# A change to a kernel

A Trainium2 kernel in raw Bass. Each change is traced through the code before it is run; then its result is given, and at the end why.

## The inputs

From the reference program:

~~~python
D_MODEL = 1024
BATCH = 1
SEQ = 512
DEPTH = 1
HEAD_DIM = 64
A_GROUPS = ((128, 1), (512, 4), (2048, 16))
A_HEADS = 4
B_Q_HEADS = 8
B_KV_HEADS = 2
B_GROUP = B_Q_HEADS // B_KV_HEADS
B_WINDOW = 128
C_HEADS = 4
X_HEADS = 4
MEM_LEN = 256
D_FF = -(-8 * D_MODEL // (3 * 256)) * 256
NUM_BUCKETS = 32
MAX_DISTANCE = 2048
BLOCK = 128
N_A_BIAS = len(A_GROUPS) * A_HEADS
N_BIAS_HEADS = N_A_BIAS + B_Q_HEADS
FGATE_BIAS = 3.0
NEG_INF = -1e30
LN_EPS = 1e-5
ALPHA = (2 * DEPTH) ** 0.25
BETA = (8 * DEPTH) ** -0.25
IN_SPLITS = (
    len(A_GROUPS) * A_HEADS * HEAD_DIM,
    len(A_GROUPS) * A_HEADS * HEAD_DIM,
    len(A_GROUPS) * A_HEADS * HEAD_DIM,
    B_Q_HEADS * HEAD_DIM,
    B_KV_HEADS * HEAD_DIM,
    B_KV_HEADS * HEAD_DIM,
    C_HEADS * HEAD_DIM,
    C_HEADS * HEAD_DIM,
    C_HEADS * HEAD_DIM,
    C_HEADS,
    3 * D_MODEL,
)
IN_WIDTH = sum(IN_SPLITS)
SPLIT_POINTS = [int(p) for p in np.cumsum(IN_SPLITS)[:-1]]
~~~

The reference program's inputs, by name, type and shape:

~~~text
x: float32 [1, 512, 1024]
mem: float32 [1, 256, 1024]
w_in: float32 [1, 1024, 6916]
b_in: float32 [1, 6916]
attn_sinks: float32 [1, 8]
w_branch_a: float32 [1, 256, 1024]
w_branch_b: float32 [1, 512, 1024]
w_branch_c: float32 [1, 256, 1024]
w_mix_out: float32 [1, 1024, 1024]
ln1_g: float32 [1, 1024]
ln1_b: float32 [1, 1024]
w_xq: float32 [1, 1024, 256]
w_xkv: float32 [1, 1024, 512]
w_xo: float32 [1, 256, 1024]
ln2_g: float32 [1, 1024]
ln2_b: float32 [1, 1024]
w_ffn_in: float32 [1, 1024, 5632]
w_ffn_out: float32 [1, 2816, 1024]
ln3_g: float32 [1, 1024]
ln3_b: float32 [1, 1024]
rel_bias: float32 [32, 20]
~~~

## The kernel

This version passes the check below. Parts that the changes do not touch are left out, as marked.

~~~python
from contextlib import ExitStack
import numpy as np
import concourse.bass as bass
from concourse import mybir
from concourse.alu_op_type import AluOpType as ALU
F32 = mybir.dt.float32
F32R = mybir.dt.float32r
BF16 = mybir.dt.bfloat16
ACT = mybir.ActivationFunctionType
P = 128
D = 1024
SEQ = 512
# ... lines 13 to 16 left out
N_AH, N_G = 4, 3
# ... lines 18 to 69 left out
PG = 31
PM = PG + 8
# ... lines 72 to 81 left out
FRONT = ([("piece", 18), ("scores", 0), ("piece", 19), ("scores", 1), ("piece", 20), ("scores", 2), ("piece", 21),
          ("scores", 3), ("piece", 22), ("piece", 23), ("piece", 24), ("forward", 0), ("piece", 25), ("piece", 26),
# ... lines 84 to 123 left out
    order += [("P1", -1), ("P4", -2), ("P3", -2), ("P6", -1), ("P5", -1), ("P7", -1), ("P2", -1), ("P4", -1), ("P3", -1)]
    for i in range(1, N_PAIR):
        for n in range(3 * i - 3, 3 * i):
            inner = n > 3 * i - 3
            order.append(("P1", n))
            if inner:
                order.append(("P4", n - 1))
            order.append(("P5", n))
            if inner:
                order.append(("P3", n - 1))
            order += [("P6", n), ("P2", n), ("P7", n)]
        n = 3 * i - 1
        order += [("K0", 2 * i), ("K4", 2 * i), ("P4", n), ("P3", n), ("K0", 2 * i + 1), ("K4", 2 * i + 1)]
    return order
GATE_OP = {key: m for m, key in enumerate(gate_products_in_order())}
N_GATE_OPS = len(GATE_OP)
N_GATE_BLOCK = 3 * (N_PAIR - 1)
GATE_HALVES = (N_HEAD_BLOCK // 2 + (N_GATE_BLOCK + 1) // 2, N_HEAD_BLOCK // 2 + N_GATE_BLOCK // 2)
def out_op(kind, k):
    return N_DEEP * OUT_PRODUCTS.index(kind) + k
def counted(p):
    if p >= PO + T_FIRST:
        return p - 2 * N_BLOCK - (T_FIRST - N_FIRST)
    return p if p < PO else p - 2 * N_BLOCK
def band_at(t):
    return 0 if t == 0 else P + (t - 1) * 256
N_SELF = 12
# ... lines 151 to 156 stand in the diff
    return [([own[0], prev[1], own[1], prev[2]], [(0, 0, 256, 0), (1, 256, 256, 128)]),
            ([own[2], prev[3], own[3]], [(2, 0, 256, 256), (3, 256, 128, 384)])]
def head_units(h):
    base = 2048 * h
    return ([("A0", h, 0, 0, 128, base), ("A0", h, 1, 128, 256, base + 128)],
            [("A0", h, 2, 0, 256, base + 384), ("A0", h, 3, 256, 256, base + 640)],
            [("A1", h, s, s * P, P, base + 896 + s * P) for s in range(TT)],
            [("A2", h, s, s * P, P, base + 1408 + s * P) for s in range(TT)])
def make_jobs():
    jobs = []
    for h in range(N_AH):
        base, pair, part = 2048 * h, h - h % 2, h % 2
        even, odd = head_units(pair), head_units(pair + 1)
        banks = [even[2 * part], odd[2 * part], even[2 * part + 1], odd[2 * part + 1]]
        g0 = band_groups(base)
        groups = [(g0[0][0], g0[0][1], "A0", h, True, False), (g0[1][0], g0[1][1], "A0", h, False, True)]
        for at, kind, b0, first in ((1, "A1", 896, True), (3, "A2", 1408, False)):
            groups.insert(at, ([base + b0 + s * P for s in range(TT)], [(s, s * P, P, s * P) for s in range(TT)],
                               kind, h, first, not first))
        jobs.append((banks, groups, sum(head_units(h), [])))
    for pair in range(N_BH // 2):
        banks, groups = [[], [], [], []], []
        for i in range(2):
            h, base = 2 * pair + i, 2048 * pair + 1024 * i
            banks[i] = [("B", h, 0, 0, 128, base), ("B", h, 1, 128, 256, base + 128)]
            banks[2 + i] = [("B", h, 2, 0, 256, base + 384), ("B", h, 3, 256, 256, base + 640)]
# ... lines 183 to 212 left out
    order, split = [], PVBC
# ... lines 214 to 220 left out
def side_work(jobs):
    side = [[] for _ in range(N_GROUP_PAIRS)]
    for j in range(4, N_SELF):
        first = 2 * j - 7 if j < 8 else C_SCORES_AT[j - 8]
# ... lines 225 to 227 left out
def build_layer(nc, A, out):
    JOBS = make_jobs() + make_cross_jobs()
    SIDE = side_work(JOBS)
    N_JOB = len(JOBS)
    units_before, groups_before = [0], [0]
    for banks, groups, _ in JOBS:
        units_before.append(units_before[-1] + sum(map(len, banks)))
        groups_before.append(groups_before[-1] + len(groups))
    bank_list = [(j, b) for j, (banks, _, _) in enumerate(JOBS) for b in range(len(banks))]
# ... lines 237 to 243 left out
    for j, (_, groups, _) in enumerate(JOBS):
        if groups[0][2] == "C":
            if j % 2 == 0:
                group_list += [(jj, g) for g in range(len(groups)) for jj in (j, j + 1)]
        else:
            group_list += [(j, g) for g in range(len(groups))]
    assert groups_before[N_SELF] == 2 * N_GROUP_PAIRS
# ... lines 251 to 265 left out
    N_OUT = FIRST_X // 2
    out_begin = [min(n for n in acc_of if acc_of[n] == 2 * k) // 2 for k in range(N_OUT)]
    out_end = [max(acc_end[2 * k], acc_end[2 * k + 1]) // 2 for k in range(N_OUT)]
# ... lines 269 to 283 left out
    with ExitStack() as ctx:
        def sem(name):
            return ctx.enter_context(nc.semaphore(name))
        def sb(name, shape, dt=F32, stack=None):
# ... lines 288 to 364 left out
            prob = sb("prob", [P, 4, 2048], F32, st)
# ... lines 366 to 473 left out
        proj_out = sem("proj_out")
# ... lines 475 to 478 left out
        pt_ps, pt_act, pt_dve, av_done = sem("pt_ps"), sem("pt_act"), sem("pt_dve"), sem("av_done")
# ... lines 480 to 513 left out
        branch_in = sem("branch_in")
        gx_whole, gx_sum, gx_hi, gx_lo = sem("gx_whole"), sem("gx_sum"), sem("gx_hi"), sem("gx_lo")
        g_t1_done, g_t2_done, g_t3_done, g_t4_done = sem("g_t1_done"), sem("g_t2_done"), sem("g_t3_done"), sem("g_t4_done")
        g_hi, g_lo, g_prod = sem("g_hi"), sem("g_lo"), sem("g_prod")
        g_seed, g_u2, g_u3, g_c22, g_c12 = sem("g_seed"), sem("g_u2"), sem("g_u3"), sem("g_c22"), sem("g_c12")
        sig_left, sig_second = sem("sig_left"), sem("sig_second")
        stored = sem("stored")
        def stat_col(kind, h, t):
            if kind == "X":
                return 48 + h * TT + t
            return {"B": 0, "C": 32}[kind] + h * TT + t
        POOL_SCALES = (1, 3)
        def prob_at(kind, at, cols):
            return (probx if kind == "X" else prob)[:, at // 2048, at % 2048:at % 2048 + cols]
        def scale_units(j):
            for kind, h, t, _, cols, at in JOBS[j][2]:
                if kind == "A0":
                    f = factor[:, t, 0, h:h + 1]
                else:
                    f = factor_s[:, 0 if kind == "A1" else 1, t, h:h + 1]
                yield prob_at(kind, at, cols), f
        def scaled_before(j):
            return sum(len(JOBS[k][2]) for k in range(j + 1) if (k in POOL_SCALES) == (j in POOL_SCALES))
        def scaled_for(j, g):
            after = len(JOBS[j][2]) - (3, 8, 8, 12)[g]
            return scaled_before(j) - after
        def exps_of(j):
            return units_before[(j | 1) + 1 if JOBS[j][1][0][2] == "C" else j + 1]
        RECIP_AT = [n + 1 for n in out_begin[N_AH:]]
        SUMS_AT = {j: 2 * j - 4 if j < 8 else C_SCORES_AT[j - 7] + 1 for j in [4, 5, 6, 7, 8, 10]}
        def score_bank(j, b):
            return (0, 1, 6, 7)[b] if j >= N_SELF else b
        def turn_bank(n):
            i = n - groups_before[N_SELF]
            return (4, 5, 0, 1, 6, 7, 4, 5)[i] if i >= 0 else 4 + n % 2
        X_RECIP = (2, 7)
        def turned_probs(n):
            i = n - groups_before[N_SELF]
            if i >= PT_SLOTS:
                return probx[:, 0, 512 * (i - PT_SLOTS):512 * (i - PT_SLOTS) + 512]
            return (ptx if i >= 0 else pt)[:, n % PT_SLOTS, :]
        def acc_half(kind, h):
            i = (h + (kind in ("A1", "A2"))) % 2
            return slice(64 * i, 64 * i + 64)
        def pt_count(n):
            first_x = groups_before[N_SELF]
            if n >= first_x + PT_SLOTS:
                return pt_act, first_x // 2 + n - first_x - PT_SLOTS + 1
            if n >= first_x:
                return pt_dve, first_x // 2 + n - first_x + 1
            return (pt_act, pt_dve)[n % 2], n // 2 + 1
        def split_slot(p):
            for first, n, hi, lo in ((PM + 2, 4, x_hi, x_lo), (PKX, 2, k_hi, k_lo), (PXQ, 2, c_hi, c_lo), (PXO + 1, 1, k_hi, k_lo)):
                if first <= p < first + n:
                    return hi[:, p - first, :], lo[:, p - first, :]
            if p == PXO:
                return c_hi[:, 2, :], c_lo[:, 2, :]
            if PF + 2 <= p < PF + 4:
                return c_hi[:, PF + 3 - p, :], c_lo[:, PF + 3 - p, :]
# ... lines 573 to 587 left out
        def x_sum(j, part):
            if j == 4:
                return (xt_hi, xt_lo)[part][:, 0:4, 256:512]
            return quarter(((s1_hi, s1_lo), (s2_hi, s2_lo), (s3_hi, s3_lo))[j - 1][part])
        def left_operand(kind, part):
            x = (xt_hi, xt_lo)[part]
# ... lines 594 to 599 left out
            return x_sum({"P5": 1, "P6": 2, "P7": 3, "P3": 4}[kind], part)
# ... lines 601 to 616 left out
        def op_slot(m, part):
            w = (w_hi, w_lo)[part][(m + 2) % 4 // 2]
# ... lines 619 to 638 left out
        def head_sum(j, part):
            if part:
                return HEAD_LOW[j - 1]
            return quarter(a4_hi) if j == 4 else quarter(a_hi[:, j - 1, :])
        def gate_sum(j, part):
            if j == 4:
                return (xt_hi, xt_lo)[part][:, 0:4, HI]
            return quarter(((gs1_hi, gs1_lo), (s2_hi, s2_lo), (gs3_hi, gs3_lo))[j - 1][part])
        def gate_left(kind, n, part):
            x = (xt_hi, xt_lo)[part]
# ... lines 649 to 654 left out
            return (head_sum if n < 0 else gate_sum)({"P5": 1, "P6": 2, "P7": 3, "P3": 4}[kind], part)
        def raw_of(n):
            return n % 2 if n >= 0 else (n + 1) % 2
        def gate_slot(n, m, part):
            at = m + 2 if n < 0 else m
            w = (w_hi, w_lo)[part][at % 4 // 2]
# ... lines 661 to 697 left out
        def h_left(kind, part):
            h = (h_hi, h_lo)[part]
# ... lines 700 to 710 left out
            return {"P5": (g1_hi, g1_lo), "P7": (g3_hi, g3_lo)}[kind][part][:, :, :]
# ... lines 712 to 718 left out
        def out_slot(m, part):
            return (w_hi, w_lo)[part][1 - m % 4 // 2][:, 512 * (m % 2):512 * (m % 2) + 512]
# ... lines 721 to 817 left out
        def _(sp):
# ... lines 819 to 879 left out
            for q in range(4):
                sp.wait_ge(lo_done, PG + 2 * q - 2)
# ... lines 882 to 893 left out
            for i in range(1, N_PAIR):
                for n in range(3 * i - 3, 3 * i):
                    if n == 0:
                        sp.wait_ge(lo_done, PG + 6)
                    elif n == 1:
                        sp.wait_ge(lo_done, PG + 8)
# ... lines 900 to 974 left out
        def _(pool):
# ... lines 976 to 1027 left out
            def scale_probs(j):
                for v, f in scale_units(j):
                    pool.tensor_scalar(v, v, f, None, ALU.mult).then_inc(prob_pool, 1)
            pool.wait_ge(factor_ready, 2)
            for j in POOL_SCALES:
                scale_probs(j)
            def widen(k):
                kind, h, _ = acc_kind[2 * k]
# ... lines 1036 to 1084 left out
        def _(act):
            def split(p):
                c = chunk_of(p)
                act.wait_ge(raw_in[c % 2], arrive_at[c])
                if p == PO:
                    act.wait_ge(prod_done, PRODUCT["P5", LAST] + 1)
                elif PO < p < PO + 3:
                    act.wait_ge(prod_done, PRODUCT["P7", LAST] + 1 if p == PO + 1 else len(PRODUCT))
                elif p == PO + T_FIRST:
                    act.wait_ge(out_prod, out_op("P6", N_DEEP))
                elif p == PO + T_FIRST + 1:
                    act.wait_ge(right_lo, out_op("P5", N_DEEP))
                elif p == PO + T_FIRST + 2:
                    act.wait_ge(piece_done, counted(PO + N_FIRST - 1) + 1)
                elif p == PO + T_FIRST + 3:
                    act.wait_ge(right_lo, out_op("P1", N_DEEP))
                elif p > PO + T_FIRST + 3:
                    act.wait_ge(out_prod, out_op("P4", 2 * (p - PO - T_FIRST - 3)))
                elif PVBC <= p < PVBC + 2:
                    act.wait_ge(g_prod, GATE_OP["P2" if p == PVBC else "P3", -1] + 1)
                elif p >= 2:
                    act.wait_ge(piece_done, counted(slot_spent(p)) if p < PO else counted(slot_spent(p) + 2) - 2)
                src, hi, _ = raw_piece(p)
                act.copy(hi, src).then_inc(hi_done, pieces_counted(p))
# ... lines 1109 to 1120 left out
            def exps(j, b):
                units = JOBS[j][0][b]
                first = bank_units_end[(j, b)] - len(units)
                for u, (kind, h, t, _, cols, at) in enumerate(units):
                    if kind[0] == "A":
                        g = int(kind[1])
                        nm, dn = stat_a[:, t, g, 0, h:h + 1], stat_a[:, t, g, 1, h:h + 1]
                    else:
                        c = stat_col(kind, h, t)
                        nm, dn = nmax[:, c:c + 1], psum_[:, c:c + 1]
                    act.wait_ge(neg_ready, first + u + 1)
                    v = prob_at(kind, at, cols)
                    act.activation(v, v, ACT.Exp, bias=nm, scale=-1.0, accum_out=dn).then_inc(exp_done, 1)
                if kind == "B" and b >= 2:
                    act.activation(esink[:, h * TT:(h + 1) * TT], nmax[:, h * TT:(h + 1) * TT], ACT.Exp,
                                   bias=sink[:, h:h + 1]).then_inc(esink_done, 1)
            def pt_drain(n):
                if pt_count(n)[0] is pt_act:
                    j, g = group_list[n]
                    act.wait_ge(pt_ps, n + 1)
                    if PT_SLOTS <= n < groups_before[N_SELF] + PT_SLOTS:
                        act.wait_ge(av_done, n - PT_SLOTS + 1)
                    w = P * len(JOBS[j][1][g][0])
                    act.copy(turned_probs(n)[:, 0:w], ps[:, turn_bank(n), 0:w]).then_inc(pt_act, 1)
            def first_part(k):
                act.wait_ge(av_done, acc_end[2 * k] + 1)
                half_ = acc_half("A0", k)
                act.copy(qk[half_, k // 2, :], ps[half_, acc_bank(2 * k), :]).then_inc(acc_act, 1)
            def recip_copy(k):
                act.wait_ge(recip_ps, k - N_AH + 1)
                act.wait_ge(acc_dve, k - 1)
                act.copy(qk[:, T_RECIP + k % 2, :], ps[:, recip_bank(k), :]).then_inc(recip_out, 1)
# ... lines 1153 to 1172 left out
            def gate_round(kind, n):
# ... lines 1174 to 1187 left out
                else:
                    act.wait_ge(piece_done, PG + 7 if first < 2 else PG + 8)
# ... lines 1190 to 1197 left out
            def gate_u2(n):
                act.wait_ge(g_prod, GATE_OP["P6", n] + 1)
                if 2 - N_HEAD_BLOCK <= n < 0:
                    act.wait_ge(proj_out, PQA + 2 * (block_no(n) - 1))
# ... lines 1202 to 1263 left out
            act.copy(one_hot_b[:, 0:SEG_N], one_hot[:, :]).then_inc(one_hot_ready, 1)
            split(PV0)
            for j in (1, 2, 3, 4):
                act.wait_ge(gx_sum, 4)
                act.copy(head_sum(j, 0), HEAD_SUMS[j - 1]).then_inc(gx_hi, 1)
            split(PV0 + 1)
            head_blocks()
            for what, n in front_for_splitters():
                if what == "split":
                    if n != AMID_SCORES:
                        split(n)
                elif what == "scores":
                    for b in range(len(JOBS[n][0])):
                        exps(n, b)
                        if (n, b) == (N_AH - 1, 1):
                            split(AMID_SCORES)
                elif what == "piece":
                    if n == 22:
                        act.wait_ge(abs_ready, 1)
                        act.activation(fl[:, 1, :, :], fl[:, 0, :, :], ACT.Exp).then_inc(act_f, 1)
                        act.wait_ge(act_f, 1)
                        act.activation(fl[:, 2, :, :], fl[:, 1, :, :], ACT.Ln, bias=1.0).then_inc(act_f, 1)
                elif what == "turns":
                    pt_drain(n)
                elif what == "forward":
                    act.wait_ge(diff_ready, 1)
# ... lines 1290 to 1306 stand in the diff
                out_hi(m)
            act.wait_ge(o_ab_lo, N_OUT_AB)
            act.wait_ge(o_lo_done, KT - N_OUT_AB)
            def sigmoid(dst, src, i, br, b):
                col = 30 + 8 * br + 2 * i + b
                return act.activation(dst, src, ACT.Sigmoid, bias=bias_t[:, col:col + 1])
            def plain_sigmoid(q):
                act.wait_ge(piece_done, PG + q + 1)
                sigmoid(sg[:, q, :], ps[:, q, :], 0, q // 2, q % 2).then_inc(sig_done, 1)
            def gate_sum_round(j, at):
                act.wait_ge(gx_sum, 4 + at)
                if j == 4:
                    act.wait_ge(piece_done, PG + 6)
                act.copy(gate_sum(j, 0), (GS1, GS2, GS3, GS4)[j - 1]).then_inc(gx_hi, 1)
            def sigmoid_left(n):
                i, br = n // 3 + 1, n % 3
                act.wait_ge(g_prod, GATE_OP["P2", n] + 1)
                act.wait_ge(merged_even, i)
                sigmoid(sg[:, 2 * br, LO], gate_a(n), i, br, 0).then_inc(sig_left, 1)
            def sigmoid_right(n):
                i, br = n // 3 + 1, n % 3
                act.wait_ge(g_prod, GATE_OP["P4", n] + 1)
                sigmoid(sg[:, 2 * br, HI], gate_c(n), i, br, 0).then_inc(sig_left, 1)
            def sigmoid_second(n):
                i, br = n // 3 + 1, n % 3
                act.wait_ge(g_c22, block_no(n) + 1)
# ... lines 1333 to 1387 left out
            for q in range(7):
                if q:
                    split(PG + q + 1)
# ... lines 1391 to 1441 left out
            for b in range(4):
                exps(N_SELF, b)
            for b in range(4):
                exps(N_SELF + 1, b)
            split(PF)
            for g in range(PT_SLOTS):
                pt_drain(gx + PT_SLOTS + g)
# ... lines 1449 to 1636 left out
        def _(dve):
# ... lines 1638 to 1644 left out
            def rest_of(p):
                dve.wait_ge(hi_done, counted(p) + 1)
                src, hi, lo = raw_piece(p)
                dve.tensor_tensor(lo, src, f32(hi), ALU.subtract).then_inc(lo_done, pieces_counted(p))
# ... lines 1649 to 1670 left out
            def drain_piece(p):
                if p == PV0 + 1:
                    dve.wait_ge(piece_done, p + 1)
                    for b in range(2):
                        dve.tensor_tensor(va[:, 2 * b:2 * b + 2, 0:256], ps[:, b, :].rearrange("p (t c) -> p t c", t=2),
                                          bv[:, 0:256].unsqueeze(1).broadcast_to([P, 2, 256]), ALU.add).then_inc(proj_out, 1)
                elif p == PV12 + 3:
                    dve.wait_ge(piece_done, p + 1)
                    for t in range(TT):
                        dve.tensor_tensor(va[:, t, 256:768], ps[:, 2 + t, :], bv[:, 256:768], ALU.add).then_inc(proj_out, 1)
                elif p == PVBC + 3:
                    dve.wait_ge(piece_done, p + 1)
                    for t in (3, 0, 1, 2):
                        dve.tensor_tensor(vbc[:, t, :], ps[:, 4 + t, 0:VBC_N], bv[:, 768:768 + VBC_N], ALU.add).then_inc(proj_out, 1)
                    dve.wait_ge(proj_out, 18 + 4)
                    dve.scalar_tensor_tensor(out=fl[:, 0, :, :], in0=vbc[:, :, 384:388], scalar=-1.0,
                                             in1=vbc[:, :, 384:388], op0=ALU.mult, op1=ALU.min).then_inc(abs_ready, 1)
                elif PQB <= p < PG:
# ... lines 1689 to 1691 left out
                    if n == 4:
# ... lines 1693 to 1697 left out
                        ins.then_inc(proj_out, 1)
                    elif n < 7:
                        tile, col = (T_QB + n, 18 + n) if n < 4 else (T_QC + n - 5, 24 + n - 5)
                        dve.tensor_scalar(qk[:, tile, :], ps[:, bank, :], bias_t[:, col:col + 1], SCALE,
                                          ALU.add, ALU.mult).then_inc(proj_out, 1)
                    else:
                        dve.tensor_scalar(qk[:, T_KC + n - 7, :], ps[:, bank, :], bias_t[:, 26 + n - 7:27 + n - 7], None,
                                          ALU.add).then_inc(proj_out, 1)
            def scores_out(j, banks=None):
                for b in banks or range(len(JOBS[j][0])):
                    units = JOBS[j][0][b]
                    dve.wait_ge(score_ps, bank_index[(j, b)] + 1)
                    bank = score_bank(j, b)
                    for kind, h, t, c0, cols, at in units:
                        dst = prob_at(kind, at, cols)
                        start = HUGE
                        if kind == "A0":
                            bias, nm = tab1[:, h, 256 - cols:256], stat_a[:, t, 0, 0, h:h + 1]
                        elif kind == "A1":
                            bias, nm = tab4[:, h, :], stat_a[:, t, 1, 0, h:h + 1]
                        elif kind == "A2":
                            bias, nm = tab16[:, h, :], stat_a[:, t, 2, 0, h:h + 1]
                        else:
                            c = stat_col(kind, h, t)
                            nm = nmax[:, c:c + 1]
                            if kind == "B":
                                bias, start = tab1[:, N_AH + h, 256 - cols:256], neg_sink[:, h:h + 1]
                            elif kind == "C":
                                bias = causal[:, SEQ - cols:]
                            else:
                                bias = zero[:, 0:cols]
                        dve.tensor_tensor_reduce(dst, ps[:, bank, c0:c0 + cols], bias, -1.0, start, ALU.add, ALU.min,
                                                 nm).then_inc(neg_ready, 1)
# ... lines 1731 to 1740 left out
            def scale_probs(j, part=slice(0, None)):
                for v, f in list(scale_units(j))[part]:
                    dve.tensor_scalar(v, v, f, None, ALU.mult).then_inc(prob_dve, 1)
            def pt_drain(n):
                if pt_count(n)[0] is pt_dve:
                    j, g = group_list[n]
                    dve.wait_ge(pt_ps, n + 1)
                    if n >= PT_SLOTS:
                        dve.wait_ge(av_done, n - PT_SLOTS + 1)
                    w = P * len(JOBS[j][1][g][0])
                    dve.tensor_copy(turned_probs(n)[:, 0:w], ps[:, turn_bank(n), 0:w]).then_inc(pt_dve, 1)
# ... lines 1752 to 1763 left out
            def out_drain(k):
                kind, h, _ = acc_kind[2 * k]
                bank = acc_bank(2 * k)
                dve.wait_ge(av_done, acc_end[2 * k + 1] + 1)
                if kind == "A0":
                    dve.wait_ge(acc_act, k + 1)
                    half_ = slice(64 * (h % 2), 64 * (h % 2) + 64)
                    o = qk[half_, h // 2, :].rearrange("p (i s) -> p i s", s=4)
                    dve.tensor_tensor(o, ps[acc_half("A1", h), bank, :].rearrange("p (s i) -> p i s", s=4), o,
                                      ALU.add).then_inc(acc_dve, 1)
                else:
                    dve.wait_ge(recip_out, k - N_AH + 1)
                    tile = {"B": T_QB, "C": T_QC}[kind] + h // 2
                    dve.tensor_tensor(qk[:, tile, :], ps[:, bank, :], qk[:, T_RECIP + k % 2, :], ALU.mult).then_inc(acc_dve, 1)
# ... lines 1778 to 1782 left out
            rest_of(2)
            x_rest(6)
            x_rest(7)
            rest_of(3)
# ... lines 1787 to 1808 left out
            def head_second(n):
# ... lines 1810 to 1817 left out
                if p < T_KA:
                    dve.tensor_scalar(dst, src, bias_t[:, p:p + 1], SCALE, ALU.add, ALU.mult).then_inc(proj_out, 2)
                else:
                    dve.tensor_scalar(dst, src, bias_t[:, p:p + 1], None, ALU.add).then_inc(proj_out, 2)
            def head_blocks():
# ... lines 1823 to 1863 left out
                rest_of(PVBC)
# ... lines 1865 to 1882 left out
            rest_of(PV0)
# ... lines 1884 to 1887 left out
            rest_of(PV0 + 1)
# ... lines 1889 to 1894 left out
            for what, n in front_for_splitters():
                if what == "split":
                    rest_of(n)
                elif what == "scores":
                    scores_out(n)
                elif what == "turns":
                    pt_drain(n + 1)
                elif what == "piece":
                    drain_piece(n)
                    if n == 28:
                        dve.wait_ge(factor_ready, 2)
                        scale_probs(0)
# ... lines 1907 to 1937 left out
                    link(dve.tensor_tensor(comb_min[:, :, :], comb_min[:, :, :], nm[2], ALU.min))
                    dve.tensor_tensor(comb_e[:, :, :, :], comb_min[:, :, :].unsqueeze(2).broadcast_to([P, TT, N_G, N_AH]),
                                      stat_nat[:, :, :, 0, :], ALU.subtract).then_inc(diff_ready, 1)
                    dve.wait_ge(comb_exp, 1)
                    link(dve.tensor_tensor(comb_z[:, :, :, :], comb_e[:, :, :, :], stat_nat[:, :, :, 1, :], ALU.mult))
                    link(dve.tensor_tensor(comb_min[:, :, :], comb_z[:, :, 0, :], comb_z[:, :, 1, :], ALU.add))
                    link(dve.tensor_tensor(comb_min[:, :, :], comb_min[:, :, :], comb_z[:, :, 2, :], ALU.add))
                    link(dve.reciprocal(comb_min[:, :, :], comb_min[:, :, :]))
                    link(dve.tensor_tensor(factor[:, :, :, :], comb_e[:, :, :, :],
                                           comb_min[:, :, :].unsqueeze(2).broadcast_to([P, TT, N_G, N_AH]), ALU.mult))
                    dve.wait_ge(moved_ps, 1)
                    split3(parts[:, :, 0:48], factor[:, :, :, :].rearrange("p t g h -> p (t g h)"),
                           rest[:, 0:48]).then_inc(fparts_ready, 1)
                elif what == "back":
                    dve.wait_ge(cumt_ps, 1)
                    dve.wait_ge(const_ready, 6)
                    for at in (0, 64):
                        dve.tensor_copy(gates_t[at:at + 3 * N_CH, :], ps[at:at + 3 * N_CH, 3, :]).then_inc(cumt_out, 1)
                    dve.wait_ge(back_ps, 1)
                    link(dve.tensor_copy(moved[:, 0:96], ps[:, 2, 0:96]))
                    msw = moved[:, 0:96].rearrange("p (g s c h) -> p g s c h", g=2, s=TT, c=3)
                    for g in range(2):
                        link(dve.tensor_tensor(factor_s[:, g, :, :], msw[:, g, :, 0, :], msw[:, g, :, 1, :], ALU.add))
                        dve.tensor_tensor(factor_s[:, g, :, :], factor_s[:, g, :, :], msw[:, g, :, 2, :], ALU.add).then_inc(factor_ready, 1)
            def out_lo(m):
# ... lines 1963 to 1982 stand in the diff
            def merge_times(i, b, br):
                f = 2 * i + b
                if br == 0:
                    if i == 0:
                        dve.wait_ge(piece_done, PG + 7 + b)
                        dve.wait_ge(sig_done, 6)
                    else:
                        dve.wait_ge(g_prod, GATE_OP["K4", f] + 1)
                    if f:
                        dve.wait_ge(merge_step, 6 * f)
                if i:
                    n = 3 * i - 3 + br
                    if b == 0:
                        dve.wait_ge(sig_left, 2 * block_no(n) + 2)
                    else:
                        dve.wait_ge(sig_second, n + 1)
                done = merge_step if br < 2 else merged_even if b == 0 else merged_odd
                dve.tensor_tensor(mt[:, br, :], ps[:, branch_banks(i, b)[br], :], sg[:, 2 * br + b, :], ALU.mult).then_inc(done, 1)
            def merge_add(i, b, br):
                dve.wait_ge(merge_step, 6 * (2 * i + b) + br + 1)
                if br == 2:
                    dve.wait_ge(merged_even if b == 0 else merged_odd, i + 1)
                dve.tensor_tensor(mt[:, 0, :], mt[:, 0, :], mt[:, br, :], ALU.add).then_inc(merge_step, 1)
            def merge_rest(f):
                dve.wait_ge(merge_step, 6 * f + 5)
# ... lines 2008 to 2045 left out
            def gate_tail(i):
# ... lines 2047 to 2062 left out
                if last:
                    rest_of(PM)
# ... lines 2065 to 2068 left out
            rest_of(PG + 2)
# ... lines 2070 to 2072 left out
            rest_of(PG + 3)
# ... lines 2074 to 2079 left out
            rest_of(PG + 4)
# ... lines 2081 to 2085 left out
            rest_of(PG + 5)
            gate_sum_rest(2, 3)
            rest_of(PG + 6)
            rest_of(PG + 7)
# ... lines 2090 to 2107 left out
            rest_of(PM + 1)
# ... lines 2109 to 2167 left out
            for p in range(PM + 2, PKX + 2):
                rest_of(p)
# ... lines 2170 to 2197 left out
            rest_of(PXQ)
            rest_of(PXQ + 1)
            turn_tile(1, 3)
            rest_of(PVX)
# ... lines 2202 to 2204 left out
            rest_of(PVX + 1)
            query_out(0, 1)
            rest_of(PXO)
            query_out(1, 0)
            rest_of(PXO + 1)
            dve.wait_ge(zero_ready, 1)
            scores_out(N_SELF)
            query_out(1, 1)
            scores_out(N_SELF + 1, [0, 1])
            cross_sums(0)
            scores_out(N_SELF + 1, [2, 3])
            dve.wait_ge(piece_done, PVX + 2)
            dve.tensor_copy(vx[:, :, :], ps[:, 2, :].rearrange("p (m c) -> p m c", m=2)).then_inc(memkv_out, 1)
            pt_drain(gx)
            pt_drain(gx + 1)
            cross_sums(1)
            pt_drain(gx + 2)
            pt_drain(gx + 3)
            rest_of(PF)
# ... lines 2224 to 2227 left out
            rest_of(PF + 1)
# ... lines 2229 to 2240 left out
            rest_of(PF + 2)
# ... lines 2242 to 2245 left out
            rest_of(PF + 3)
# ... lines 2247 to 2319 left out
            def ffn_block(n):
# ... lines 2321 to 2337 left out
                if n == LAST:
                    rest_of(PO)
# ... lines 2340 to 2377 left out
            rest_of(PO + 1)
# ... lines 2379 to 2410 left out
            rest_of(PO + 2)
# ... lines 2412 to 2416 left out
            rest_of(PO + 3)
# ... lines 2418 to 2425 left out
            rest_of(PO + 4)
            h_rest("P6")
            h_rest("P3")
            rest_of(PO + 5)
# ... lines 2430 to 2435 left out
            rest_of(PO + 6)
# ... lines 2437 to 2442 left out
            rest_of(PO + 7)
# ... lines 2444 to 2475 left out
            for k in range(N_DEEP):
                out_rest("P7", k)
                if k < 2:
                    rest_of(PO + T_FIRST + k)
            out_rest("P3", 0)
            rest_of(PO + T_FIRST + 2)
# ... lines 2482 to 2486 left out
            rest_of(PO + T_FIRST + 3)
# ... lines 2488 to 2490 left out
            rest_of(PO + FF_T - 2)
            rest_of(PO + FF_T - 1)
# ... lines 2493 to 2502 left out
        def _(pe):
# ... lines 2504 to 2537 left out
            def keep_warm(n):
                for _ in range(n):
# ... lines 2540 to 2568 left out
            def gate_product(kind, n):
# ... lines 2570 to 2575 left out
                if kind == "P1":
                    if n == -N_HEAD_BLOCK:
                        pe.wait_ge(proj_out, 4)
                        pe.wait_ge(seg_ready, 2)
                    elif n == 1 - N_HEAD_BLOCK:
                        pe.wait_ge(proj_out, PQA)
# ... lines 2582 to 2647 left out
            def scores(j, banks=None):
                banks = list(banks or range(len(JOBS[j][0])))
                for some in [banks[i:i + 2] for i in range(0, len(banks), 2)]:
                    for b in some:
                        prev = [(jj, bb) for jj, bb in bank_list if jj < j and score_bank(jj, bb) == score_bank(j, b)]
                        if prev:
                            pe.wait_ge(neg_ready, bank_units_end[prev[-1]])
                    n_units = len(JOBS[j][0][some[0]])
                    for u in range(n_units):
                        for b in some:
                            kind, h, t, c0, cols, at = JOBS[j][0][b][u]
                            q, k = operands(kind, h, t)
                            ins = pe.matmul(ps[:, score_bank(j, b), c0:c0 + cols], q, k, start=True, stop=kind != "C")
                            if u == n_units - 1 and kind != "C":
                                ins.then_inc(score_ps, 1)
                        for b in some:
                            kind, h, t, c0, cols, at = JOBS[j][0][b][u]
                            if kind == "C":
                                one, gates = key_gates(h, cols)
                                ins = pe.matmul(ps[:, score_bank(j, b), c0:c0 + cols], one, gates, start=False, stop=True)
                                if u == n_units - 1:
                                    ins.then_inc(score_ps, 1)
# ... lines 2670 to 2680 left out
            def turn_probs(n):
                j, g = group_list[n]
                offs = JOBS[j][1][g][0]
                if j >= N_SELF:
                    pe.wait_ge(exp_done, units_before[j] + 4 * (g // 2 + 1))
                elif j >= N_AH:
                    pe.wait_ge(exp_done, exps_of(j))
                else:
                    pe.wait_ge(prob_pool if j in POOL_SCALES else prob_dve, scaled_for(j, g))
                if n >= 2 and j < N_SELF:
                    pe.wait_ge(*pt_count(n - 2))
                kind = JOBS[j][1][g][2]
                for c, at in enumerate(offs):
                    ins = pe.transpose(ps[:, turn_bank(n), c * P:(c + 1) * P], prob_at(kind, at, P), ident[:, :])
                ins.then_inc(pt_ps, 1)
            def turn_recip(k):
                pe.wait_ge(recip_wide, k - N_AH + 1)
                pe.wait_ge(acc_dve, k)
                for t in range(TT):
                    cols = slice(t * P, (t + 1) * P)
                    ins = pe.transpose(ps[:, recip_bank(k), cols], qk[:, T_WIDE + k % 2, cols], ident[:, :])
                ins.then_inc(recip_ps, 1)
# ... lines 2703 to 2707 left out
            def times_v(n):
                work = []
                for i in (n, n + 1):
                    j, g = group_list[i]
                    _, products, kind, h, first, last = JOBS[j][1][g]
                    m = acc_of[i]
                    pe.wait_ge(*pt_count(i))
                    if first and 4 <= m < FIRST_X:
                        pe.wait_ge(acc_dve, m // 2 - 1)
                        if m // 2 > N_AH:
                            pe.wait_ge(recip_out, m // 2 - N_AH)
                    work.append([(ps[acc_half(kind, h), acc_bank(m), q0:q0 + cols], v_tile(kind, h, kb),
                                  turned_probs(i)[:, c0:c0 + cols], first and x == 0, last and x == len(products) - 1)
                                 for x, (kb, c0, cols, q0) in enumerate(products)])
                a, b = work
                for x in range(max(len(a), len(b))):
                    for one in (a, b):
                        y = x - max(len(a), len(b)) + len(one)
                        if y >= 0:
                            dst, lhs, rhs, start, stop = one[y]
                            ins = pe.matmul(dst, lhs, rhs, start=start, stop=stop, skip_group_check=True)
                            if y == len(one) - 1:
                                ins.then_inc(av_done, 1)
            for what, n in FRONT:
                if what == "scores":
                    if n == 0:
                        pe.wait_ge(proj_out, 18)
                    scores(n)
                elif what == "piece":
# ... lines 2737 to 2743 left out
                    else:
                        m = p - PQB
                        pe.wait_ge(proj_out, 18 + m + 1)
                        tile_piece(p, 4 + (m + 3) % 4)
                elif what == "turns":
                    pe.wait_ge(proj_out, 22 + 7)
                    turn_probs(n)
                    turn_probs(n + 1)
# ... lines 2752 to 2761 left out
                    ins.then_inc(moved_ps, 1)
                    pe.wait_ge(lparts_ready, 1)
                    lv = lparts[:, :, :].rearrange("p c (t h) -> p c t h", t=TT)
                    for t in range(TT):
                        for s in range(t + 1):
                            m = upper[:, 0:P] if s == t else upper[:, P:2 * P]
                            ins = pe.matmul(ps[:, 1, 12 * t:12 * t + 12], m, lv[:, :, s, :], start=(s == 0), stop=(s == t))
                    ins.then_inc(cum_ps, 1)
                else:
                    pe.wait_ge(cum_ready, 1)
                    for at in (0, 64):
                        for t in range(TT):
                            ins = pe.matmul(ps[at:at + 3 * N_CH, 3, t * P:(t + 1) * P],
                                            cparts[:, t, :, :].rearrange("p h c -> p (h c)"), shift[:, 384:384 + P], start=True,
                                            stop=True)
                    ins.then_inc(cumt_ps, 1)
                    pe.wait_ge(fparts_ready, 1)
                    fv = parts[:, :, 0:48].rearrange("p c (t g h) -> p c t g h", t=TT, g=N_G)
                    back = ps[:, 2, 0:96].rearrange("p (g s c h) -> p g s c h", g=2, s=TT, c=3)
                    for s in range(TT):
                        for t in range(TT):
                            c = 384 + s - P * t
                            ins = pe.matmul(back[:, :, s, :, :], shift[:, c:c + 4 * (P - 1) + 1:4],
                                            fv[:, :, t, 1:3, :].rearrange("p c g h -> p g c h"), start=(t == 0), stop=(t == TT - 1))
                    ins.then_inc(back_ps, 1)
# ... lines 2787 to 2806 stand in the diff
                    p = PG + q
                    if first and q == 0:
                        pe.wait_ge(neg_ready, units_before[N_SELF])
                    if first and q == 4:
                        pe.wait_ge(pt_act, N_GROUP_PAIRS)
                        pe.wait_ge(pt_dve, N_GROUP_PAIRS)
                    pe.wait_ge(lo_done, i * 8 + (p + 1))
                    if q == 0 and not first:
                        pe.wait_ge(merged_even, i)
                    if q == 1 and not first:
                        pe.wait_ge(merged_odd, i)
                    tile_piece(p, q, ks=range(GATE_AHEAD if first and q == 0 else 0, KT))
                for b in range(2):
                    p = PG + 6 + b
                    pe.wait_ge(lo_done, i * 8 + (p + 1))
                    pe.wait_ge(o_ab_lo, N_OUT_AB)
                    pe.wait_ge(o_lo_done, KT - N_OUT_AB)
                    if first:
                        pe.wait_ge(acc_dve, N_OUT)
                    pe.wait_ge(sig_done, i * 6 + (1 if b == 0 else 4))
                    wh, wl = (w[p % 2][:, :].rearrange("p (k c) -> p k c", k=KT) for w in (w_hi, w_lo))
                    for bank, (k0, k1) in zip((6, 7, 0) if b == 0 else (1, 2, 3), ((0, 2), (2, 6), (6, 8))):
                        for k in range(k0, k1):
                            ins = mm3(ps[:, bank, :], wh[:, k, :], wl[:, k, :], o_hi[:, k, :], o_lo[:, k, :], k == k0, k == k1 - 1)
                    ins.then_inc(piece_done, 1)
# ... lines 2832 to 2874 left out
            def rows_tail(p0, n_k, n_tail, t, a_hi, a_lo, ready=None, halves=(0, 1), part=slice(0, None)):
                ks = range(n_k - n_tail, n_k)[part]
# ... lines 2877 to 2926 left out
            rows_tail(PM, KT, N_TAIL, 3, m_hi, m_lo, halves=(1,), part=slice(0, 2))
            turn_tile(1, 2)
            rows_tail(PM, KT, N_TAIL, 3, m_hi, m_lo, halves=(1,), part=slice(2, None))
# ... lines 2930 to 2943 left out
            def memory_values(n, part=range(4)):
                pe.wait_ge(lo_done, PVX + n + 1)
                ins = v_piece_two(pe, PVX + n, w_hi, w_lo, memt_hi, memt_lo, ps, 4 * n, range(2), lambda t: (2, 256 * t), mm3,
                                  natural, part)
                if part[-1] == 3:
# ... lines 2949 to 2960 left out
            scores(N_SELF)
# ... lines 2962 to 2964 left out
            scores(N_SELF + 1)
            memory_values(0, range(2, 4))
            memory_values(1)
            turn_probs(gx)
            turn_probs(gx + 1)
            pe.wait_ge(neg_ready, bank_units_end[(N_SELF + 1, 1)])
            turn_probs(gx + 2)
            turn_probs(gx + 3)
# ... lines 2973 to 2975 left out
            turn_probs(gx + 4)
            turn_probs(gx + 5)
            pe.wait_ge(*pt_count(gx + 1))
            turn_probs(gx + 6)
            turn_probs(gx + 7)
            times_v(gx)
            times_v(gx + 2)
            pe.wait_ge(*pt_count(gx + 5))
            turn_cross_recip(1)
            times_v(gx + 4)
            times_v(gx + 6)
            pe.wait_ge(oxl_done, 1)
            for t in range(2):
                rows_tail(PXO, 2, 2, t, ox_hi, ox_lo, part=slice(0, 1))
            pe.wait_ge(oxl_done, 3)
            for t in range(2):
                rows_tail(PXO, 2, 2, t, ox_hi, ox_lo, part=slice(1, 2))
            pe.wait_ge(oxl_done, 4)
            rows_tail(PXO, 2, 2, 2, ox_hi, ox_lo)
            rows_tail(PXO, 2, 2, 3, ox_hi, ox_lo, halves=(0,), part=slice(0, 1))
            turn_tile_halves(0)
            rows_tail(PXO, 2, 2, 3, ox_hi, ox_lo, halves=(0,), part=slice(1, 2))
# ... lines 2998 to 3145 left out
def v_piece_two(pe, p, w_hi, w_lo, x_hi, x_lo, ps, k0, tiles, place, mm3, pick, part=range(4)):
    wh, wl = (w[p % 2][:, :].rearrange("p (k c) -> p k c", k=4) for w in (w_hi, w_lo))
    for kk in part:
# ... lines 3149 to 3176 left out
~~~

## The check

Each version is built for the chip and then run in the instruction-level simulator with its race detector on. The run must end, and the outputs must be finite and agree with the reference within bounds. A version can fail by a data race, a semaphore race, a deadlock, NaN or inf, wrong values, a read of memory that it has not written, or a refusal by the build. The simulator fills memory that was never written with NaN and refuses most reads of bytes that still belong to an earlier tile. The race detector takes semaphore waits and drains, with what follows from them, as order. Queue order serves between TensorE's matmuls and transposes, except in the row-tile case below; on another engine it does not order a compute instruction's write after an earlier compute instruction's read, whatever the distance. It also counts as data races, when nothing orders them, two engines on one PSUM bank and 32-partition quadrant, reads included; two matmuls from different row tiles of one tiling mode into one bank and quadrant; and two Pool instructions in which different Q7 cores both read or both write the same 16 partitions, the cores being counted from each operand's start partition. A wait on an engine's compute instruction covers its earlier compute instructions. Most reads of SBUF or PSUM bytes last written under another tensor's name are refused, padding included.

## Change 1, to the kernel above

~~~diff
--- before.py
+++ after.py
@@ -151,6 +151,7 @@
 N_GROUP_PAIRS = 22
 C_AT = [0, 128, 384, 768]
 C_SCORES_AT = [10, 12, 14, 16]
+PAIRED = range(1, 17, 2)
 def band_groups(base):
     own = [base + band_at(t) + (P if t else 0) for t in range(TT)]
     prev = [None] + [base + band_at(t) for t in range(1, TT)]
@@ -1290,17 +1291,35 @@
                     act.activation(comb_e[:, :, :, :], comb_e[:, :, :, :], ACT.Exp).then_inc(comb_exp, 1)
             def out_hi(m):
                 act.copy(o_hi[:, m, :], qk[:, OUT_TILES[m], :]).then_inc(o_hi_done, 1)
-            for i in range(N_GROUP_PAIRS):
+            def out_first(i):
+                if i in out_end[:N_AH]:
+                    first_part(out_end.index(i))
+            def out_recip(i):
+                if i in RECIP_AT:
+                    recip_copy(N_AH + RECIP_AT.index(i))
+            def side_exps(i):
+                for j, b in SIDE[i]:
+                    exps(j, b)
+            pt_drain(2)
+            split(PG + 1)
+            for i in PAIRED:
+                if i > 1:
+                    pt_drain(2 * i)
+                out_first(i - 1)
+                side_exps(i - 1)
+                pt_drain(2 * i + 2)
+                out_first(i)
+                out_recip(i)
+                out_recip(i + 1)
+                side_exps(i)
+            first_alone = PAIRED[-1] + 2
+            pt_drain(2 * first_alone)
+            for i in range(first_alone, N_GROUP_PAIRS):
                 if i + 1 < N_GROUP_PAIRS:
                     pt_drain(2 * i + 2)
-                if i - 1 in out_end[:N_AH]:
-                    first_part(out_end.index(i - 1))
-                if i == 0:
-                    split(PG + 1)
-                if i in RECIP_AT:
-                    recip_copy(N_AH + RECIP_AT.index(i))
-                for j, b in SIDE[i - 1] if i else []:
-                    exps(j, b)
+                out_first(i - 1)
+                out_recip(i)
+                side_exps(i - 1)
             act.wait_ge(av_done, groups_before[N_SELF])
             act.wait_ge(acc_dve, N_OUT)
             for m in range(N_OUT_AB, KT):
@@ -1963,20 +1982,41 @@
                 dve.wait_ge(o_hi_done, m - N_OUT_AB + 1)
                 dve.tensor_tensor(o_lo[:, m, :], qk[:, OUT_TILES[m], :], f32(o_hi[:, m, :]), ALU.subtract).then_inc(o_lo_done, 1)
             dve.wait_ge(table_in, 16 * N_TAB_ALL)
-            for i in range(N_GROUP_PAIRS):
-                if i + 1 < N_GROUP_PAIRS:
-                    pt_drain(2 * i + 3)
-                if i == 0:
-                    rest_of(PG + 1)
-                if i < 2:
-                    scale_probs(2, slice(6 * i, 6 * i + 6))
+            def side_sums(i):
                 for j in range(N_AH, N_SELF):
                     if SUMS_AT.get(j) == i:
                         sums_out(j)
-                if i - 1 in out_end:
-                    out_drain(out_end.index(i - 1))
-                for jj, b in SIDE[i]:
-                    scores_out(jj, [b])
+            def drain_ended(i):
+                if i in out_end:
+                    out_drain(out_end.index(i))
+            def side_scores(i, part):
+                for j, b in SIDE[i][part]:
+                    scores_out(j, [b])
+            both = slice(0, 2)
+            pt_drain(3)
+            rest_of(PG + 1)
+            scale_probs(2, slice(0, 6))
+            for i in PAIRED:
+                if i > 1:
+                    pt_drain(2 * i + 1)
+                else:
+                    scale_probs(2, slice(6, 12))
+                side_sums(i)
+                drain_ended(i - 1)
+                side_scores(i, both)
+                side_scores(i + 1, slice(0, 1))
+                pt_drain(2 * i + 3)
+                side_scores(i + 1, slice(1, 2))
+                side_sums(i + 1)
+                drain_ended(i)
+            first_alone = PAIRED[-1] + 2
+            pt_drain(2 * first_alone + 1)
+            for i in range(first_alone, N_GROUP_PAIRS):
+                if i + 1 < N_GROUP_PAIRS:
+                    pt_drain(2 * i + 3)
+                side_sums(i)
+                drain_ended(i - 1)
+                side_scores(i, both)
             out_drain(N_OUT - 1)
             for m in range(N_OUT_AB, KT):
                 out_lo(m)
@@ -2787,20 +2827,40 @@
             pe.wait_ge(factor_ready, 2)
             pe.wait_ge(cumt_out, 2)
             pe.wait_ge(const_ready, 6)
-            for i in range(N_GROUP_PAIRS):
+            def side_scores(i):
+                if SIDE[i]:
+                    scores(SIDE[i][0][0], [b for _, b in SIDE[i]])
+            def out_recip(i):
+                if i in RECIP_AT:
+                    turn_recip(N_AH + RECIP_AT.index(i))
+            def turn_both(i):
+                turn_probs(2 * i)
+                turn_probs(2 * i + 1)
+            turn_both(1)
+            pe.wait_ge(proj_out, 22 + 9)
+            times_v(0)
+            first_alone = PAIRED[-1] + 2
+            for i in PAIRED:
+                if i > 1:
+                    turn_both(i)
+                side_scores(i)
+                side_scores(i + 1)
+                turn_both(i + 1)
+                out_recip(i)
+                out_recip(i + 1)
+                times_v(2 * i)
+                if i + 2 == first_alone:
+                    turn_both(first_alone)
+                times_v(2 * i + 2)
+            for i in range(first_alone, N_GROUP_PAIRS):
                 if 2 * i + 2 == group_index[(N_SELF - 2, 0)]:
                     pe.wait_ge(lo_done, PG + 1)
                     pe.wait_ge(neg_ready, bank_units_end[(N_SELF - 1, 0)])
                     tile_piece(PG, 0, signal=False, ks=range(GATE_AHEAD))
                 if i + 1 < N_GROUP_PAIRS:
-                    turn_probs(2 * i + 2)
-                    turn_probs(2 * i + 3)
-                if SIDE[i]:
-                    scores(SIDE[i][0][0], [b for _, b in SIDE[i]])
-                if i in RECIP_AT:
-                    turn_recip(N_AH + RECIP_AT.index(i))
-                if i == 0:
-                    pe.wait_ge(proj_out, 22 + 9)
+                    turn_both(i + 1)
+                side_scores(i)
+                out_recip(i)
                 times_v(2 * i)
             def gate_iteration(i, first=False):
                 for q in range(6):
~~~

### Trace

1. Hunks in order.
   - Hunk 1 adds `PAIRED = range(1, 17, 2)`: 1, 3, ..., 15, so `first_alone` = 17 on each engine.
   - Hunk 2 (ScalarE) reorders `pt_drain`, `first_part`, `recip_copy`, `exps`, `split(PG + 1)`. It touches, among others, pt slots, qk, prob and the semaphores pt_act, acc_act, recip_out, exp_done, hi_done.
   - Hunk 3 (VectorE) reorders `pt_drain`, `scale_probs(2)`, `sums_out`, `out_drain`, `scores_out`. It touches, among others, pt_dve, prob_dve, acc_dve, neg_ready, rsum_ready and lo_done.
   - Hunk 4 (TensorE) groups turns and products by two pairs. It touches banks 4 and 5 (turns), the score banks, the accumulator banks and the recip bank.

2. Is each item still issued exactly once?
   - TensorE turns: `turn_both(1)`, then for i=1 `turn_both(2)`, for i=3 `turn_both(3)`, `turn_both(4)`, up to i=15 with 15 and 16, then `turn_both(first_alone)` = 17 between times_v(30) and times_v(32). The tail does 18 to 21. Pair 0 is turned before, in FRONT "turns".
   - Products: times_v(0), then 2,4, ..., 30,32, then 34 to 42.
   - TensorE side scores: i=1..16, then 17..21. Index 0 is dropped.
   - ScalarE drains: 2; i=1 does 4; i=3 does 6, 8; i=15 does 30, 32; then 34; the tail does 36 to 42. Its side_exps cover 0..16 in the pairs and 16 in the tail (i=17 calls side_exps(16)). The loop at i=15 does side_exps(14) and side_exps(15), so 16 comes once.
   - VectorE drains: 3; 5; 7, 9; ...; 31, 33; 35; 37 to 43.
   Counts match.

3. Is index 0 of SIDE empty? `first = 2 * j - 7 if j < 8`: j=4 gives 1, so job 4 starts at index 1, job 5 at 3, 6 at 5, 7 at 7. C jobs start at 10, 12, 14, 16. Lines 225 to 227 are left out; four banks, two per index, fit B jobs at 1,2, 3,4, 5,6, 7,8. C jobs at 10,11, 12,13, 14,15, 16,17 are likely, though perhaps with one bank per index. The old ScalarE exps used SIDE[i-1], so SIDE[0] was once covered; VectorE and TensorE now omit 0, which is empty on the visible formula.

4. Order of first_part: the old body did it at i for i-1 in out_end. The new body has out_first(i-1), out_first(i) for i=1..15, covering 0..15, then 16..20. The last A-head end: a head has four groups (g0, A1, g1, A2), so two pairs per head, 16 groups in 8 pairs. out_end for the heads is 1, 3, 5, 7. Covered once each.

5. Turn bank rule. `turn_probs(n)` waits `pt_count(n - 2)` and writes bank 4 + n%2. turn_both(i+1) needs the drain of pair i. TensorE at i=3 runs turn_both(3), which needs the drains of 4 and 5: ScalarE does pt_drain(4) at i=1 in its second position and VectorE pt_drain(5) there too. Does either drain wait for products not yet issued? ScalarE's `act.wait_ge(av_done, n - PT_SLOTS + 1)` needs PT_SLOTS. `for g in range(PT_SLOTS): pt_drain(gx + PT_SLOTS + g)` together with `turned_probs` and 8 cross groups gives PT_SLOTS = 4.
   - n=4 waits av_done >= 1, n=5 waits >= 2: times_v(0), issued before the loop.
   - n=6,7 (turn 3, trip i=3) wait for products 2,3, issued at the end of i=1. Yes.
   - n=8,9 (turn 4) wait av_done 5 and 6: products 4 and 5, times_v(4) at the end of i=1.
   - Trip i=3: times_v(6) waits pt_count(6), (7).
   - Last paired trip: turn_both(17) sits after times_v(30). Its drain n=34 waits av_done >= 31, satisfied by times_v(30). turn_both(17) waits the drains of 32 and 33, which wait products 28, 29, from i=13. Good.
   - Tail i=17: turn_both(18) waits drains 34, 35; drain 36 waits product 32. Good.

6. av_done as a count. times_v(2i) signals both groups, all from TensorE in order, so the count is a prefix. A pair's interleave may end b before a, but y aligns both lists to end together: a first, then b. Unchanged.

7. Scores against side timing. TensorE i=1: turns are ahead, then side_scores(1), side_scores(2). scores() waits neg_ready for the previous user of the same bank. Job 4's banks 0,1 need job 3's units read in FRONT, already done. side_scores(2) uses banks 2,3, previous user job 3. For i=3: job 5, banks 0,1 wait job 4's banks 0,1, drained by VectorE `side_scores(1, both)`. Banks 2,3 wait `side_scores(2, slice(0,1))` and `slice(1,2)`, the latter after pt_drain(5). pt_drain(5) needs turn 2, which TensorE issues right after the scores without a wait on them. Fine.

8. Do accumulators and side scores share banks? `score_bank` is b in 0..3, and turns use 4 and 5, so accumulators are likely 6,7, by `acc_bank`, left out. recip_bank is left out too. A turned reciprocal waits `acc_dve >= k`, which is out_drain(k-1).

9. RECIP_AT, the tight place. `RECIP_AT = [n + 1 for n in out_begin[N_AH:]]`. B jobs: group pairs 8 onward. Each B pair of heads has 2 groups per head, 4 groups or 2 pairs if ordered by head; an output k gathers accumulators 2k, 2k+1, two heads. So B outputs k=4..7 span pairs (8,9), (10,11), (12,13), (14,15), and C outputs 8,9 span pairs 16 to 21. C jobs are 4 (8..11), 12 groups in 6 pairs: three groups each, so three pairs per output: 16..18 and 19..21. RECIP_AT = 9, 11, 13, 15, 17, 20.

10. Trip i=9 on TensorE: turn_both(9), scores 9, 10, turn_both(10), then turn_recip(4), which waits `recip_wide >= 1` and `acc_dve >= 4`, i.e. out_drain(3) (end 7). Then times_v(18), times_v(20). Pair 10 starts output 5: `if first and 4 <= m < FIRST_X` waits `acc_dve >= m//2 - 1` = 4 for k=5, and `recip_out >= 1`. On VectorE out_drain(3) is `drain_ended(7)`, at the end of trip 7; it waits av_done for groups up to 15 and comes after pt_drain(17). TensorE trip 7: turn_both(8) precedes times_v(14), which issues without waiting on out_drain(3). Good. recip_copy(4) on ScalarE waits `recip_ps >= 1` and `acc_dve >= 3`: it comes in trip 9 after pt_drain(20).
    Drain 20 needs turn 10 (before turn_recip) and av_done 17: times_v(16), issued in trip 7. Trip 7's times_v(16), pair 8, begins output 4: waits `acc_dve >= 3`, which is out_drain(2), end 5, `drain_ended(5)` at VectorE trip 5. Fine.

11. Who fills recip_wide in time? It comes from sums (SUMS_AT: j=4:4, 5:6, 6:8, 7:10, 8:12-or-so, 10) and the widening on Pool, left out. `2 * j - 4`: 4, 6, 8, 10. j=8: C_SCORES_AT[1]+1 = 13; j=10: C_SCORES_AT[3]+1 = 17. Sums for j wait on exps: job 4 exps are side_exps(1), (2). ScalarE: side_exps(2) is at trip 3 first half. VectorE side_sums(4) is trip 3's end. TensorE need not pass anything later than turn_both(4). Job 7: scores indices 7,8, exps 8 at ScalarE trip 9 before pt_drain(20); sums 10 at VectorE trip 9's end, after pt_drain(21). turn_recip of output 7 is at 15. Output 4 (job 4) needs recip at 9. Good.
    j=8: does sums 8 cover jobs 8 and 9? It sits at 13, where job 9's scores (12,13) have side_exps(13) only at ScalarE trip 15 second... trip 13 second half does side_exps(13).    On the count of C columns (`C_AT` = 0, 128, 384, 768, so 1280 per head) two heads need five banks of 512. `exps_of` waits `(j | 1) + 1` for C, so the banks of a C pair appear to mix both heads: job 8 with three banks (indices 10, 11), job 9 with two (12). Then sums at 13 need only side_exps(12), which ScalarE issues early in trip 13. No cycle.

12. Who orders `scores_out` writes into `prob` after TensorE's transposes of the old contents? `scores_out` waits only `score_ps`; its safety comes from TensorE having issued the old turns before the score matmul. So compare turns ahead of each index.
    - Index 1 (job 4, slab 0): turns 0, 1 are ahead. Index 3 (slab 1): turn 3 is ahead. Index 5: turn 5. Index 7: turn 7. Exactly enough.
    - Index 10 (job 8): formerly after turn_probs(22), (23), pair 11. Now in trip 9: `turn_both(9)`, `side_scores(9)`, `side_scores(10)`, `turn_both(10)`. Only pairs up to 9 are ahead.
    Pairs 10 and 11 belong to job 5 in slab 1 (`base = 2048 * pair`). If job 8's first two banks carry head 0 and head 1, with head 1 in slab 1, VectorE's `tensor_tensor_reduce(dst, ...)` in trip 9 overwrites probabilities that turns 20 to 23 still read. Nothing else orders them: no wait on pt_ps lies between for turns 22, 23.
    - Index 14: formerly after turn 15, now after turn 13 only; job 7's slab 3 (pairs 14, 15) has the same exposure.

13. The bases of C units are in left-out lines. A packed base (1280 per head) would keep job 8 in slab 0, which is free after turn 9. Yet the old starts 10 and 14 are exactly the first indices at which slabs 0,1 and then 2,3 were all turned, with index 13 idle. That fits one slab per head.

14. Weighing. Counts, drains, accumulators, reciprocals and semaphore totals close with no cycle. The exposed access is VectorE's score write of jobs 8 and 10 into `prob`, which lost two pairs of turns as its cover. The forecast is a data race there, with wrong values behind it. The remaining doubt is the unseen C layout: if it is packed, the version passes, with `turn_both(i)` before `side_scores(i)` as the closing line.

Verdict before the run: it fails with a data race (chance of passing: 42 in 100).

### Result

The version failed with a data race.

~~~text
RaceCondition: Single-core race (core 0)
READ(prob) without proper synchronization with prior op WRITE(prob) which is DVE instruction #403, but this READ is only synchronized with DVE instructions through #400.
Prior Instruction I-3195 : DVE TENSOR_TENSOR_REDUCE_ADD_MIN out=[dt.float32@prob_set+2432:[[8192, 128], [1, 384]], dt.float32@nmax_set+38:[[64, 128], [1, 1]]] in=[dt.float32@ps_set+640:[[4096, 128], [1, 384]], dt.float32@qk_set+7296:[[11264, 128], [1, 384]], 300000000000000000000000000000000000000, -1] isa_opcode=174 verify=True op_name=TENSOR_TENSOR_REDUCE_ADD_MIN rd1_en=True subdim=0 shape=CustomDveShape.TTSS imm2=0.0 row=1 perf_max=0 stateful=False 
Current Instruction I-6355 :  PE Matmult wait:S[pt_act]>=11 out=[dt.float32@ps_set+2048:[[4096, 128], [1, 128]]] in=[dt.float32@ident_set:[[128, 128], [1, 128]], dt.float32@prob_set+2560:[[8192, 128], [1, 128]]] start_tensor_calc=True stop_tensor_calc=True is_transpose=True tile_size=(128, 128) tile_position=(0, 0) 
~~~

## Trying a fix

Step 12 found this fault. `nmax_set+38` is C head 1, t=2; `prob_set+2432` is `C_AT[2]` in slab 1. `pt_act>=11` marks `turn_probs(22)`, reading `prob_set+2560`. Indices 10 and 14 must follow `turn_both(11)` and `turn_both(15)`. Later `C_SCORES_AT` values would push job 11 past its exponentials.

~~~diff
--- before.py
+++ after.py
@@ -153,4 +153,5 @@
 C_SCORES_AT = [10, 12, 14, 16]
 PAIRED = range(1, 17, 2)
+C_OPENS = C_SCORES_AT[::2]
 def band_groups(base):
     own = [base + band_at(t) + (P if t else 0) for t in range(TT)]
@@ -2004,8 +2005,12 @@
                 side_sums(i)
                 drain_ended(i - 1)
+                if i - 1 in C_OPENS:
+                    side_scores(i - 1, both)
                 side_scores(i, both)
-                side_scores(i + 1, slice(0, 1))
+                if i + 1 not in C_OPENS:
+                    side_scores(i + 1, slice(0, 1))
                 pt_drain(2 * i + 3)
-                side_scores(i + 1, slice(1, 2))
+                if i + 1 not in C_OPENS:
+                    side_scores(i + 1, slice(1, 2))
                 side_sums(i + 1)
                 drain_ended(i)
@@ -2844,6 +2849,9 @@
                 if i > 1:
                     turn_both(i)
+                if i - 1 in C_OPENS:
+                    side_scores(i - 1)
                 side_scores(i)
-                side_scores(i + 1)
+                if i + 1 not in C_OPENS:
+                    side_scores(i + 1)
                 turn_both(i + 1)
                 out_recip(i)
~~~

Index 10 moves to trip 11 behind turns 22 and 23, index 14 to trip 15 behind turns 30 and 31, in the same order on TensorE and VectorE. ScalarE already takes `side_exps(10)` and `side_exps(14)` in those trips, so the counts stay. Index 12 or 16 reuses banks 0 and 1 within its trip and waits only for earlier VectorE score reads. The left-out side layout and a second hidden race remain the risk, judged moderate. Chance of passing: 80 in 100.

The patched version passed the check.

The run confirms that no race is left once indices 10 and 14 follow turns 22, 23 and 30, 31; it was not run on a chip. The patch cures the fault, but loses those indices' early issue: trips 9 and 13 hold one index, trips 11 and 15 three. Index 14 was not tested alone and rests on left-out lines. "past its exponentials" is inverted: with job 11 at 17, `side_exps(17)` would follow `pt_drain(38)`, which likely needs them.

## Why change 1 failed

`scores_out` waits only `score_ps`, so its own wait protects the old contents of `prob` only where TensorE issued their transposes before the score matmuls. The unpaired loop did that at i = 10, before `SIDE[10]`. In the paired loop VectorE writes the second bank of index 10 after `pt_drain(21)`, whose wait on `pt_ps` covers turns 20 and 21; nothing covers turns 22 and 23. The rule comes from the code and the check. A chip would be harmed too: engines run independently unless a semaphore orders them, so turn 22 can transpose new scores.

The trace in hindsight. The forecast before the run was right. Step 12 decided it, naming slab 1 and, among its turns, 22 and 23. Its range "turns 20 to 23" is too wide: the message shows head 1 in bank 1, which VectorE takes after `pt_drain(21)`, so turns 20 and 21 are ordered before that write. For the same reason step 14's "lost two pairs of turns as its cover" is false of that write, which lost one pair. The message settles step 13's doubt in favour of one slab per head.

Step 13's alternative, a packed base of 1280 per head, did not hold: it would start head 1 at 1280, but the message puts it in slab 1. Step 2, "cover 0..16 in the pairs", is false: the paired trips cover 0 to 15, and 16 comes once in the tail.

Steps 3, 8, 11 and 13 guessed at left-out lines (bank split, accumulator banks, C bases). Step 3's C indices through 13 also clash with step 13's "index 13 idle"; neither is shown.

The second exposure, index 14 issued after pair 13 only, is absent from the patched version, which issues it in trip 15 behind `turn_both(15)`. It was not run alone.

To carry over. When a loop is regrouped so that producer work for trip i + 1 issues ahead of trip i + 1's reads, check, for each buffer the producer's result overwrites, that the write is still ordered after its last reader, by a wait that covers the reader or by the reader's issue ahead of the producer that the write waits for.
